# A change to a kernel

A Trainium2 kernel in raw Bass. Each change is traced through the code before it is run; then its result is given, and at the end why.

## The inputs

From the reference program:

~~~python
D_MODEL = 1024
BATCH = 1
SEQ = 512
DEPTH = 1
CHUNK = 64
N_PREV_CHUNKS = 8
BAND_CHUNKS = N_PREV_CHUNKS + 1
N_HEADS = 16
HEAD_DIM = 64
D_ATTN = N_HEADS * HEAD_DIM
D_CONV = D_MODEL
CONV_WIDTH = 3
MAX_REL = 256
D_FF = 4 * D_MODEL
N_BRANCHES = 2
EPS = 1e-6
NEG_INF = -1e30
Q_BLOCK = 128
SB_WIDTH = D_MODEL // 2
SB_HEAD_DIM = 64
SB_HEADS = SB_WIDTH // SB_HEAD_DIM
ML_WIDTH = D_MODEL - SB_WIDTH
ML_HEADS = 4
ML_HEAD_DIM = ML_WIDTH // ML_HEADS
MIX_WIDTH = SB_WIDTH + ML_WIDTH
CONV_WIDTH_2 = 4
IN_SIZES = (SB_WIDTH, SB_WIDTH, SB_WIDTH, 2 * ML_WIDTH, ML_WIDTH, ML_WIDTH, ML_HEADS, ML_HEADS)
IN_WIDTH = 3 * SB_WIDTH + 4 * ML_WIDTH + 2 * ML_HEADS
PEER_HEADS = 8
PEER_NKEYS = 128
PEER_EXPERTS = PEER_NKEYS * PEER_NKEYS
PEER_TOPK = 16
PEER_QDIM = 256
PEER_HALF = PEER_QDIM // 2
PEER_TOKEN_BLOCK = 128
N_MOD = 6
_drawn_inputs = setup_inputs
def setup_inputs(seed=0):
    out = dict(first_inputs(seed))
    for name, value in second_inputs(seed + 1).items():
        if name != "x":
            out[name + "_2"] = value
    return out
def setup_inputs(seed=0):
    import zlib
    import numpy as np
    out = dict(_drawn_inputs(seed))
    spreads = {}
    factors = {'q_norm_g': 7.044,
     'k_norm_g': 8.0,
     'conv_b': 3.798,
     'b_gate': 7.142,
     'g_norm1_2': 7.891,
     'b_igate_2': 64.0,
     'b_fgate_2': 3.47,
     'g_q_sb_2': 8.0,
     'g_k_sb_2': 8.0,
     'g_out_sb_2': 45.507,
     'g_out_ml_2': 29.055,
     'g_norm2_2': 12.988}
    for name, (base, spread) in spreads.items():
        noise = np.random.default_rng([zlib.crc32(name.encode()), seed]).standard_normal(out[name].shape)
        drawn = base * np.exp(spread * noise) if base else spread * noise
        out[name] = __import__('jax').numpy.asarray(drawn.astype(out[name].dtype))
    for name, factor in factors.items():
        out[name] = (out[name] * factor).astype(out[name].dtype)
    return out
~~~

## The kernel

This version passes the check below. Parts that the changes do not touch are left out, as marked.

~~~python
from contextlib import ExitStack
import concourse.bass as bass
from concourse import mybir
F32 = mybir.dt.float32
U32 = mybir.dt.uint32
ACT = mybir.ActivationFunctionType
ALU = mybir.AluOpType
AX = mybir.AxisListType
S, D, P = 512, 1024, 128
T, HALVES, TT = 256, 2, 2
KT = D // P
EPS = 1e-6
# ... lines 13 to 16 left out
NML, HDML = 4, 128
SBW = NH2 * HD2
# ... lines 19 to 23 left out
LAX = {"skip_group_check": True}
COLS = {}
# ... lines 26 to 32 left out
(CG, XC, BG, GC, GA, CP, Q1, K1, V1, AP_, WO, UP, DN, ADA, Q2, K2, V2, VM, QKM, OM, WO2, PQ) = range(22)
COUNT = {CG: 4, XC: 4, BG: 4, GC: 4, GA: 4, CP: 4, Q1: 4, K1: 4, V1: 4, AP_: 4, WO: 4, UP: 16, DN: 16, ADA: 24,
         Q2: 2, K2: 2, V2: 2, VM: 2, QKM: 4, OM: 2, WO2: 4, PQ: 8}
WHERE = {CG: ("w_in", 4096), XC: ("w_in", 5120), BG: ("w_in", 3072), Q1: ("w_in", 0), K1: ("w_in", 1024),
# ... lines 37 to 58 left out
ADA_EARLY, ADA_FIRST = 18, 6
def evacuates(n):
    _, kind, i = SEQ[n]
# ... lines 62 to 106 left out
BUF, TIMES, BEFORE = {}, {}, {}
# ... lines 108 to 119 left out
    _, kind, i = SEQ[n]
    return 8 * FILL1.index(kind) + 2 * i + t
def build(nc, a, out):
    ctx = ExitStack()
    with ctx:
        def sb(name, shape, dt=F32):
            return ctx.enter_context(nc.sbuf_tensor(name, shape, dt))
        def sem(name):
            return ctx.enter_context(nc.semaphore(name))
# ... lines 129 to 132 left out
        ident = sb("ident", [P, P])
        ones_d = sb("ones_d", [P, P])
        half_sel = sb("half_sel", [P, 70])
        ml_sel = sb("ml_sel", [P, 67])
        spread = sb("spread", [P, 8, HD1])
# ... lines 138 to 140 left out
        after = sb("after", [P, P])
# ... lines 142 to 144 left out
        scr = sb("scr", [P, 4, T])
        rstd = sb("rstd", [P, T])
        spare = sb("spare", [P, 4, T])
        toep = sb("toep", [P, 2, 512])
        hroot = sb("hroot", [P, T])
# ... lines 150 to 156 left out
        w_if = sb("w_if", [P, KT, 2 * NML])
# ... lines 158 to 178 left out
        PS = ctx.enter_context(nc.psum_tensor("PS", [P, 8, 512], F32))
        PSF = PS[:, :, :].rearrange("p b n -> p (b n)")
# ... lines 181 to 188 left out
        X = [units(0, 8), units(64, 8)]
        GA_ = [units(64, 8), units(0, 8)]
        H = units(8, 8)
        PROB = rows_of(72, 4, 512)
# ... lines 193 to 199 left out
        QS, KS, VS, VL, KM, QM = units(16, 4), units(20, 4), rows_of(24, TT, SBW), rows_of(28, TT, SBW), units(32, 4), units(36, 4)
        KS0, VS0, VL0, KM0 = units(40, 4), rows_of(44, TT, SBW), rows_of(48, TT, SBW), units(52, 4)
        OMT = units(56, 4)
        QKR = rows_of(72, 8, T + 3)
        SBB = [(60, 64, 67.5, 72, 75.5), (60, 0, 3.5, 72, 75.5)]
        def mixed(m):
            return QS[:, m, :] if m < 4 else H[:, m - 4, :]
        QUERY = units(16, 8)
# ... lines 208 to 215 left out
        UV = [uv0[:, r, :] for r in range(NUV0)] + [ringf[:, r * 2 * D:(r + 1) * 2 * D] for r in range(NRING)]
# ... lines 217 to 219 left out
        PROBT = [scr, spare]
# ... lines 221 to 225 left out
        def sb_bufs(hf):
            n = ncausal(hf)
            neg, z0, z1, a0, a1 = (flat(u, n) for u in SBB[hf])
            return neg, [z0, z1], [a0, a1, scr[:, :, :].rearrange("p a t -> p (a t)")[:, 0:n]]
# ... lines 230 to 233 left out
        def col(name, k=0):
            return par[:, COLS[name] + k:COLS[name] + k + 1]
# ... lines 236 to 241 left out
        sq_done, ms_done, rt_done, rr_done, hb_done, hn_done = (sem(n) for n in (
            "sq_done", "ms_done", "rt_done", "rr_done", "hb_done", "hn_done"))
# ... lines 244 to 257 left out
        ml_qk, ml_bc, ml_arg, ml_exp, ml_em, ml_p, ml_mm, ml_abs, ml_max, ml_rec, ml_y, mixed_gain = (sem(n) for n in (
            "ml_qk", "ml_bc", "ml_arg", "ml_exp", "ml_em", "ml_p", "ml_mm", "ml_abs", "ml_max", "ml_rec", "ml_y",
            "mixed_gain"))
# ... lines 261 to 268 left out
            eng.wait_ge(tile_done, 2 * PE_BLOCK[n] + t + 1)
        def evac_wait(eng, n, t):
            eng.wait_ge(evac[LANE[n][t]], LANE_NO[n][t] + 1)
        def out_tile(n, t):
# ... lines 273 to 278 stand in the diff
            elif on_pe(e):
                eng.wait_ge(moe_mm, PE_NO[e] + 1)
            else:
                eng.wait_ge(acc_done, e + 1 - PE_NO[e])
        block = ctx.enter_context(nc.Block())
        @block.sync
        def _(sp):
            def toeplitz(hf, h):
# ... lines 287 to 291 left out
                src = a["rel_pad"].tensor
                sp.dma_start(toep[0:64, h % 2, 64:w], bass.AP(src, h * 640 + 64, [[1, 64], [1, w - 64]]))\
                    .then_inc(toep_loaded[h % 2], 16)
                sp.dma_start(toep[64:128, h % 2, 0:w], bass.AP(src, h * 640 + 64, [[1, 64], [1, w]]))\
# ... lines 296 to 312 left out
            for n in range(NB):
                hf, kind, i = SEQ[n]
                if (hf, kind, i) == (0, XC, 0):
                    sp.dma_start(w_if[:, :, :], a["w_if"].rearrange("p (k g) -> p k g", g=2 * NML)).then_inc(w_if_loaded, 16)
# ... lines 317 to 333 left out
                if (hf, kind, i) == (0, PQ, 0):
# ... lines 335 to 337 left out
                    sp.wait_ge(hn_done, 24)
                    sp.dma_start(kv_dram, flat(20, 16 * T)).then_inc(kv_stored, 16)
                if (kind, i) == (PQ, 0):
                    sp.wait_ge(mixed_gain, 4 * (hf + 1))
# ... lines 342 to 348 left out
        def _(gp):
            gp.memset(ones_d[:, :], 1.0 / D).then_inc(consts, 1)
            gp.memset(epsc[:, :], EPS).then_inc(consts, 1)
            gp.memset(half_sel[:, :], 0.0).then_inc(consts, 1)
            gp.memset(ml_sel[:, :], 0.0).then_inc(consts, 1)
            gp.memset(spread[:, :, :], 0.0).then_inc(consts, 1)
            gp.memset(ident[:, :], 0.0).then_inc(consts, 1)
# ... lines 356 to 360 left out
            gp.memset(half_sel[0:64, 6:7], 1.0 / HD1).then_inc(consts, 1)
            gp.memset(half_sel[64:128, 7:8], 1.0 / HD1).then_inc(consts, 1)
            gp.wait_ge(consts, 12)
            gp.memset(ml_sel[:, 3:4], 1.0 / HDML).then_inc(consts, 1)
# ... lines 365 to 405 left out
        def _(pe):
            def expert_steps():
                yield
                for g in range(1, NG + 1):
                    for s in range(*GROUPS[g - 1]):
                        if on_pe(s):
# ... lines 412 to 418 left out
                            for j in range(2):
                                mm = pe.matmul(PS[:, 6 + j, :], diag[:, n % 4, :], UV[BUF[s]][:, D + 512 * j:D + 512 * j + 512],
                                               start=begins, stop=ends, **LAX)
                            mm.then_inc(moe_mm, 1)
                    yield
            experts_pe = expert_steps()
            def weights_block(n, moving, token_major=False, first=True, last=True, fresh=None, single=False, steps=True):
                pe.wait_ge(w_loaded[n % NRING], 16 * (n // NRING + 1))
                for t in range(2):
                    if first and LANE_NO[n][t]:
                        pe.wait_ge(evac[LANE[n][t]], LANE_NO[n][t])
                    for k in range(KT):
# ... lines 431 to 434 left out
                        if token_major:
                            mm = pe.matmul(out_tile(n, t), mv[:, t * P:(t + 1) * P], w,
                                           start=first and k == 0, stop=last and k == KT - 1)
                        else:
                            mm = pe.matmul(out_tile(n, t), w[:, t * P:(t + 1) * P], mv,
# ... lines 440 to 442 left out
                    mm.then_inc(tile_done, 1)
# ... lines 444 to 453 left out
            def h(k):
                return H[:, k, :]
            def rms(a_):
                for k in range(KT):
# ... lines 458 to 491 stand in the diff
                for t in range(2):
                    evac_wait(pe, NO[hf, V1, 2], t)
                    evac_wait(pe, NO[hf, V1, 3], t)
                for i in range(4):
                    for t in range(2):
                        evac_wait(pe, NO[hf, BG, i], t)
                pe.wait_ge(hn_done, 32 * hf + 16)
                def scores(*items):
# ... lines 500 to 502 left out
                    for own in range(1 - hf, 2):
                        for i in items:
# ... lines 505 to 507 left out
                            if own:
                                pe.matmul(PS[:, i % 3, T * hf:T * hf + w], q, k_[o:o + HD1, hd // 2, 0:w],
                                          start=hf == 0, stop=True, **LAX).then_inc(s_mm, 1)
                            else:
                                pe.matmul(PS[:, i % 3, 0:T], q, K[0][o:o + HD1, hd // 2, :], start=True, stop=True, **LAX)
                def transposes(i):
# ... lines 514 to 517 left out
                    for kt in range(qt + 1):
                        mm = pe.transpose(PS[:, 3 + i % 2, kt * P:(kt + 1) * P], PROB[:, i % 4, kt * P:(kt + 1) * P],
                                          ident[:, :])
                    mm.then_inc(p_xpose, 1)
                def values(pair):
# ... lines 523 to 526 left out
                    for kt in range(n_kt):
                        vv = V[0][:, kt, :] if hf and kt < 2 else v[:, kt - 2 * hf, :]
                        c0 = P if kt == 2 * hf + 1 else 0
                        for odd in range(2):
                            hd, o = 2 * pair + odd, HD1 * odd
                            mm = pe.matmul(PS[o:o + HD1, 5, c0:T], vv[:, hd * HD1:(hd + 1) * HD1], PROBT[odd][:, kt, c0:T],
                                           start=kt == 0, stop=kt == n_kt - 1, **LAX)
                            if kt == n_kt - 1:
                                mm.then_inc(pv_mm, 1)
# ... lines 536 to 557 left out
            def stick_breaking(hf):
                _, _, ab = sb_bufs(hf)
                base, nkt, R0 = NH2 * hf, 2 * hf + 2, 1024
                def logits(c):
# ... lines 562 to 564 left out
                    for kt in range(nkt):
                        at, qs = causal(hf, kt)
                        k_ = KS0[o:o + HD2, c // 2, kt * P:(kt + 1) * P] if hf and kt < 2 else \
                            KS[o:o + HD2, c // 2, (kt - 2 * hf) * P:(kt - 2 * hf + 1) * P]
                        mm = pe.matmul(PSF[:, at], k_, QS[o:o + HD2, c // 2, qs], start=kt % 2 == 0, stop=True, **LAX)
                    mm.then_inc(z_mm, 1)
                def sums(c):
# ... lines 572 to 575 left out
                    for kt in range(nkt):
                        at, qs = causal(hf, kt)
                        mm = pe.matmul(PSF[:, R0 + at.start:R0 + at.stop], tri[:, :], a_[:, at],
                                       start=kt % 2 == 0, stop=True, **LAX)
                        for k2 in range(kt + 1, nkt):
                            at2, qs2 = causal(hf, k2)
                            mm = pe.matmul(PSF[:, R0 + at.start + qs2.start - qs.start:R0 + at.stop], ones_1[:, 0:P],
                                           a_[:, at2], start=False, stop=True, **LAX)
                    mm.then_inc(r_mm, 1)
                def values(c):
# ... lines 586 to 589 left out
                    for kt in range(nkt):
                        at, qs = causal(hf, kt)
                        vv = VS0[:, kt, :] if hf and kt < 2 else VS[:, kt - 2 * hf, :]
                        mm = pe.matmul(PS[o:o + HD2, 4 + pair % 2, qs],
                                       vv[:, c * HD2:(c + 1) * HD2], ab[c % 3][:, at],
                                       start=kt == 0, stop=kt == nkt - 1, **LAX)
                    mm.then_inc(y_mm, 1)
# ... lines 597 to 609 left out
            def mlstm(hf):
                _, _, ab = sb_bufs(hf)
                base, nkt = NML * hf, 2 * hf + 2
# ... lines 613 to 615 left out
                def scores(e):
# ... lines 617 to 619 left out
                    sel = ident[0:NML, e:e + 1].broadcast_to([NML, P])
                    pe.matmul(PS[:, 2, 0:T], sel, row_c, start=True, stop=True)
                    pe.matmul(PS[:, 3, 0:T], sel, row_f, start=True, stop=True).then_inc(ml_bc, 1)
# ... lines 623 to 626 left out
                    for kt in range(nkt):
                        at, qs = causal(hf, kt)
                        k_ = KM0[:, e, kt * P:(kt + 1) * P] if hf and kt < 2 else \
                            KM[:, e, (kt - 2 * hf) * P:(kt - 2 * hf + 1) * P]
                        mm = pe.matmul(PSF[:, at], k_, QM[:, e, qs], start=kt % 2 == 0, stop=True, **LAX)
                    mm.then_inc(ml_qk, 1)
                def values(e):
# ... lines 634 to 636 left out
                    for kt in range(nkt):
                        at, qs = causal(hf, kt)
                        vv = VL0[:, kt, :] if hf and kt < 2 else VL[:, kt - 2 * hf, :]
                        pe.matmul(PS[:, 4 + e % 2, qs], vv[:, e * HDML:(e + 1) * HDML], ab[e % 2][:, at],
                                  start=kt == 0, stop=kt == nkt - 1, **LAX)
                    for kt in range(nkt):
                        at, qs = causal(hf, kt)
                        mm = pe.matmul(PS[:, 4 + e % 2, T + qs.start:2 * T], ones_1[:, 0:P], ab[e % 2][:, at],
                                       start=kt == 0, stop=kt == nkt - 1, **LAX)
                    mm.then_inc(ml_mm, 1)
                scores(0)
                for e in range(NML):
                    if e + 1 < NML:
                        scores(e + 1)
                    values(e)
                pe.wait_ge(ml_y, NML * (hf + 1))
# ... lines 653 to 673 stand in the diff
                attention(hf)
                plain(hf, AP_, lambda k: Q[:, k, :])
                pe.wait_ge(merged_done, 8 * (hf + 1))
                plain(hf, WO, lambda k: GCM[:, k, :])
                def modulation(i):
                    pe.wait_ge(ada_acc, KT * (i + 1))
                    for t in range(2):
                        pe.matmul(PS[:, 5, 2 * i + t:2 * i + t + 1], ada_sums[:, i, t * P:(t + 1) * P], ones_1[:, 0:1],
# ... lines 682 to 700 left out
                    pe.wait_ge(mod_done, 1)
                    for i in range(ADA_EARLY, COUNT[ADA]):
                        modulation(i)
                plain(hf, QKM, h, fresh=KT * (4 * hf + 2))
                m = 0
# ... lines 706 to 728 stand in the diff
                        evac_wait(pe, NO[hf, V2, i], t)
                if hf:
                    pe.wait_ge(kv_loaded, 16)
                pe.wait_ge(gate_row, 8 * hf + 2)
                stick_breaking(hf)
                pe.wait_ge(z_in, NH2 * (hf + 1))
                pe.wait_ge(gate_row, 8 * hf + 8)
                for kt in range(TT):
                    mm = pe.transpose(PS[:, 0, kt * NML:(kt + 1) * NML], row_b[:, kt * P:(kt + 1) * P], ident[0:NML, 0:NML])
                mm.then_inc(b_xpose, 1)
                for i in range(2):
                    for t in range(2):
# ... lines 741 to 750 stand in the diff
                rms(4 * hf + 3)
                pe.wait_ge(sub_loaded, 16 * (hf + 1))
                def side_scores(m):
                    evac_wait(pe, NO[hf, PQ, m // 2], m % 2)
                    if m >= 2:
                        pe.wait_ge(sc_done, 16 * hf + m - 1)
                    for tt in range(TT):
                        mm = pe.matmul(PS[:, 4 + m % 2, tt * P:(tt + 1) * P], QUERY[:, m % 8, tt * P:(tt + 1) * P],
                                       SUBT[:, m, :], start=True, stop=True, **LAX)
                    mm.then_inc(sc_mm, 1)
# ... lines 761 to 775 left out
                for g in range(8):
                    src, tt, part = H if g < 4 else X[hf], g % 4 // 2, g % 2
                    if g >= 2:
                        pe.wait_ge(tok_copy, 10 * hf + g - 1)
                    for j in range(4):
                        mm = pe.transpose(PS[:, 4 + g % 2, j * P:(j + 1) * P],
                                          src[:, 4 * part + j, tt * P:(tt + 1) * P], ident[:, :])
                    mm.then_inc(tok_xpose, 1)
                if hf == 0:
                    for g in range(2):
                        pe.wait_ge(tok_copy, 7 + g)
                        for j in range(4):
                            k = 40 + 4 * g + j
                            mm = pe.matmul(PS[:, 4 + g, j * P:(j + 1) * P], mod[:, k:k + 1].broadcast_to([P, P]),
                                           ident[:, :], start=True, stop=True, **LAX)
                        mm.then_inc(tok_xpose, 1)
# ... lines 792 to 798 left out
        def _(act):
# ... lines 800 to 839 left out
            def rms_squares(a_, src, ready):
                ready_for(ACT.Sqrt)
                for k in range(KT):
# ... lines 843 to 845 left out
                    act.activation(scr[:, k % 4, :], src[:, k, :], ACT.Square).then_inc(rms_sq, 1)
# ... lines 847 to 865 left out
            def head_root(hf, which):
                at = 32 * hf + 8 * which
# ... lines 868 to 940 left out
            def half(hf):
# ... lines 942 to 957 left out
                for i in range(16):
                    n = NO[hf, UP, i]
                    for t in range(2):
# ... lines 961 to 964 left out
                        act.activation(u, u, ACT.Square).then_inc(relu_sq, 1)
# ... lines 966 to 994 left out
                act.activation(row_a, row_a, ACT.Ln, bias=ones_1[0:NML, 0:1]).then_inc(gate_act, 1)
# ... lines 996 to 998 left out
                act.wait_ge(ms_done, 32 * hf + 24)
# ... lines 1000 to 1011 left out
                for c in range(NH2):
# ... lines 1013 to 1019 left out
                    dst = VL[:, t, BW * i:BW * i + BW] if kind == VM else OMT[:, 2 * i + t, :]
# ... lines 1021 to 1023 left out
                    elif hf:
                        owe(1)
                    settle()
                for j in range(4):
                    evac_wait(act, NO[hf, OM, j // 2], j % 2)
                    act.activation(OMT[:, j, :], OMT[:, j, :], ACT.Tanh, scale=0.5).then_inc(om_tanh, 1)
                nkt, mb = 2 * hf + 2, NML * hf
                act.wait_ge(y_mm, NH2 * (hf + 1))
                def ml_exps(e):
# ... lines 1033 to 1035 left out
                    act.activation(scr[:, e % 2, :], PS[:, 3, 0:T], ACT.Exp, scale=-1.0).then_inc(ml_em, 1)
# ... lines 1037 to 1039 left out
                for e in range(NML):
                    if e + 1 < NML:
                        ml_exps(e + 1)
                    act.wait_ge(ml_mm, mb + e + 1)
                    if e >= 2:
                        act.wait_ge(ml_y, mb + e - 1)
# ... lines 1046 to 1055 stand in the diff
                def score_copy(m):
                    act.wait_ge(sc_mm, 16 * hf + m + 1)
                    act.activation(SCORES.rearrange("p (t m) n -> p t m n", m=16)[:, :, m, :],
                                   PS[:, 4 + m % 2, 0:T].rearrange("p (t n) -> p t n", n=NK),
                                   ACT.Copy).then_inc(sc_done, 1)
# ... lines 1061 to 1079 left out
                for g in range(8 if hf else 10):
# ... lines 1081 to 1085 left out
                    act.activation(dst, PS[:, 4 + g % 2, :], ACT.Copy).then_inc(tok_copy, 1)
# ... lines 1087 to 1100 left out
        def _(dve):
            square = [P, TOPK, TOPK]
            def routing(item):
# ... lines 1104 to 1108 left out
                dve.tensor_tensor(cand.rearrange("p (i j) -> p i j", j=TOPK), side_v[0].unsqueeze(2).broadcast_to(square),
                                  side_v[1].unsqueeze(1).broadcast_to(square), ALU.add).then_inc(cand_done, 1)
# ... lines 1111 to 1127 left out
                dve.tensor_tensor(oh, pos[:, :, :].rearrange("p s k -> p (s k)").unsqueeze(2).broadcast_to([P, 32, 16]),
                                  iota16[:, :].unsqueeze(1).broadcast_to([P, 32, 16]), ALU.is_equal).then_inc(picked, 1)
                dve.wait_ge(picked, 5 * item + 3)
                keys = lists_i[:, 32 * it:32 * it + 32].rearrange("p (s i) -> p s i", s=2)
                dve.tensor_tensor(oh4, oh4, keys.unsqueeze(2).broadcast_to([P, 2, TOPK, 16]), ALU.mult).then_inc(picked, 1)
# ... lines 1133 to 1135 left out
                dve.scalar_tensor_tensor(experts[:, 16 * it:16 * it + 16], picks[:, 0, :], float(NK), picks[:, 1, :],
                                         ALU.mult, ALU.add).then_inc(routed, 1)
# ... lines 1138 to 1164 left out
            def accumulate(g):
                dve.wait_ge(coef_done, g + 1)
                for s in range(*GROUPS[g]):
                    if not on_pe(s):
# ... lines 1169 to 1172 left out
                        if n == (s // NSLOT) * NSLOT - PE_NO[s // NSLOT * NSLOT]:
                            dve.tensor_scalar(acc[:, :], v, c, None, ALU.mult).then_inc(acc_done, 1)
                        else:
                            dve.wait_ge(acc_done, n)
                            dve.scalar_tensor_tensor(acc[:, :], v, c, acc[:, :], ALU.mult, ALU.add).then_inc(acc_done, 1)
            def finish(t):
# ... lines 1179 to 1187 left out
                dve.tensor_tensor(acc[:, :], acc[:, :], gate2[:, :], ALU.mult).then_inc(fin_a, 1 if shared else 2)
# ... lines 1189 to 1224 left out
            def rms_scale(a_, src, gain):
                dve.wait_ge(rms_rec, a_ + 1)
                for k in range(KT):
                    dve.scalar_tensor_tensor(H[:, k, :], src[:, k, :], gain(k), rstd[:, :], ALU.mult, ALU.mult)\
                        .then_inc(h_done, 1)
            def rms_modulate(a_, g, src):
                n0 = KT * (2 * (a_ // 4) + g)
                dve.wait_ge(rms_rec, a_ + 1)
                for k in range(KT):
                    dve.scalar_tensor_tensor(H[:, k, :], src[:, k, :], gs[:, g, k:k + 1], rstd[:, :],
                                             ALU.mult, ALU.mult).then_inc(h_pre, 1)
                    dve.wait_ge(h_pre, n0 + k + 1)
                    dve.tensor_scalar(H[:, k, :], H[:, k, :], mod[:, 24 * g + k:24 * g + k + 1], None, ALU.add)\
                        .then_inc(h_done, 1)
# ... lines 1239 to 1247 stand in the diff
                base = 2 * NH1 * hf
                def biased(i):
                    hd, qt = divmod(i, TT)
                    w = (2 * hf + qt + 1) * P
# ... lines 1252 to 1255 left out
                    dve.scalar_tensor_tensor(PROB[:, i % 4, 0:w], PS[:, i % 3, 0:w], HD1 ** -0.5,
                                             toep[:, hd % 2, w - 1::-1], ALU.mult, ALU.add).then_inc(s_biased, 1)
# ... lines 1258 to 1267 left out
                def y_copy(pair):
                    dve.wait_ge(pv_mm, NH1 * hf + 2 * pair + 2)
                    dve.tensor_copy(Q[:, pair, :], PS[:, 5, 0:T]).then_inc(y_done, 1)
                def fill_tile(j):
                    kind, i, t = FILL1[j // 8], j % 8 // 2, j % 2
                    n = NO[hf, kind, i]
                    if kind == CP:
                        tile_wait(dve, n, t)
                        evac_wait(dve, NO[hf, GC, i], t)
                        dve.scalar_tensor_tensor(GCM[:, j % 8, :], GCM[:, j % 8, :], 1.0, out_tile(n, t),
                                                 ALU.add, ALU.mult).then_inc(evac_sem(n, t), 1)
                biased(0)
                biased(1)
                for i in range(N_ITEMS + 1):
# ... lines 1282 to 1289 left out
                    for j in filled(i):
                        if j % 2:
                            tick(hf, FILL1[j // 8], j % 8 // 2)
                        elif hf and j in MORE:
                            next(experts_dve)
                y_copy(7)
            def half(hf):
# ... lines 1297 to 1300 left out
                def modulation(kind):
                    for _, i in zip(range(N_ADA[kind]), ada):
                        n, ac = NO[0, ADA, i], ada_sums[:, i, :]
                        dve.wait_ge(w_loaded[n % NRING], 16 * (n // NRING + 1))
                        dve.tensor_scalar(ac, ring[:, n % NRING, 0, :], silu_c[:, 0:1], None, ALU.mult).then_inc(ada_acc, 1)
                        for k in range(1, KT):
                            dve.wait_ge(ada_acc, KT * i + k)
                            dve.scalar_tensor_tensor(ac, ring[:, n % NRING, k, :], silu_c[:, k:k + 1], ac, ALU.mult, ALU.add)\
                                .then_inc(ada_acc, 1)
                def mod_part(g):
                    c0, c1 = ((0, 2 * ADA_EARLY), (2 * ADA_EARLY, 48))[g]
                    dve.wait_ge(ada_mm, c1)
                    dve.tensor_tensor(mod[:, c0:c1], PS[:, 5, c0:c1], par[:, COLS["b_ada"] + c0:COLS["b_ada"] + c1], ALU.add)\
                        .then_inc(mod_done, 1)
                    dve.wait_ge(mod_done, g + 1)
                    gain = COLS[("norm1_2", "norm2_2")[g]]
                    dve.scalar_tensor_tensor(gs[:, g, :], mod[:, 24 * g + 8:24 * g + 16], 1.0, par[:, gain:gain + 8],
                                             ALU.add, ALU.mult).then_inc(gain_done, 1)
# ... lines 1319 to 1323 left out
                only_ticks(hf, Q1)
                for which, kind, tiles, gain in ((0, K1, Q, "q_g"), (1, V1, K[hf], "k_g")):
                    for i in range(4):
                        if i == 1:
# ... lines 1328 to 1335 stand in the diff
                    dve.memset(UC[:, :, 0:2], 0.0).then_inc(carried, 1)
                else:
                    dve.wait_ge(x_stored, 16)
                    dve.tensor_copy(UC[:, :, 0:2], ucarry[:, :, :]).then_inc(carried, 1)
# ... lines 1340 to 1342 left out
                for i in range(4):
                    n = NO[hf, XC, i]
                    for t in range(2):
# ... lines 1346 to 1348 left out
                        dve.tensor_tensor(u, out_tile(n, t), u, ALU.mult).then_inc(evac_sem(n, t), 1)
# ... lines 1350 to 1357 left out
                for i in range(4):
                    n = NO[hf, BG, i]
                    for t in range(2):
                        j = 2 * i + t
                        c, at = tmp[:, j % 2, :], 8 * hf + j
# ... lines 1363 to 1365 left out
                        dve.tensor_scalar(c, UC[:, j, 2:T + 2], col("conv_w", 16 + j), col("conv_b", j), ALU.mult, ALU.add)\
                            .then_inc(conv_a, 1)
                        dve.wait_ge(conv_a, 2 * at + 1)
                        dve.scalar_tensor_tensor(c, UC[:, j, 1:T + 1], col("conv_w", 8 + j), c, ALU.mult, ALU.add)\
                            .then_inc(conv_a, 1)
                        dve.wait_ge(conv_a, 2 * at + 2)
                        dve.scalar_tensor_tensor(c, UC[:, j, 0:T], col("conv_w", j), c, ALU.mult, ALU.add).then_inc(conv_b, 1)
                        dve.wait_ge(conv_b, at + 1)
                        tile_wait(dve, n, t)
                        dve.tensor_tensor(YC[hf][:, j, :], out_tile(n, t), c, ALU.mult).then_inc(evac_sem(n, t), 1)
# ... lines 1376 to 1389 left out
                for i in range(4):
                    n = NO[hf, WO, i]
                    for t in range(2):
                        tile_wait(dve, n, t)
                        dve.scalar_tensor_tensor(x[:, 2 * i + t, :], out_tile(n, t), 0.5, x[:, 2 * i + t, :],
                                                 ALU.mult, ALU.add).then_inc(evac_sem(n, t), 1)
# ... lines 1396 to 1421 left out
                def conv(j):
                    i, t = divmod(j, 2)
                    c, at = tmp[:, j % 2, :], 4 * (8 * hf + j)
# ... lines 1425 to 1427 left out
                    dve.tensor_scalar(c, QKR[:, j, 3:T + 3], col("conv_w_2", 24 + j), None, ALU.mult).then_inc(conv2, 1)
                    for back in (1, 2, 3):
                        dve.wait_ge(conv2, at + back)
                        dve.scalar_tensor_tensor(c, QKR[:, j, 3 - back:T + 3 - back], col("conv_w_2", 8 * (3 - back) + j), c,
                                                 ALU.mult, ALU.add).then_inc(conv2, 1)
                def silu(j):
                    dve.wait_ge(tanh_qk, 8 * hf + j + 1)
                    dst = (QM if j < 4 else KM)[:, j % 4, :]
                    dve.scalar_tensor_tensor(dst, dst, 1.0, tmp[:, j % 2, :], ALU.add, ALU.mult).then_inc(silu_qk, 1)
# ... lines 1437 to 1449 left out
                dve.memset(neg, 0.0).then_inc(neg_done, 1)
                dve.wait_ge(neg_done, 5 * hf + 1)
                for j in range(2):
                    c0 = T * (2 * hf + j)
# ... lines 1454 to 1465 stand in the diff
                    if part == 0:
                        dve.wait_ge(gate_act, 3 * hf + 3)
                        dve.wait_ge(gate_row, at + 2)
                        dve.scalar_tensor_tensor(row_f, row_f, 0.0, row_a, ALU.min, ALU.subtract).then_inc(gate_row, 1)
                        dve.wait_ge(gate_row, at + 3)
                        dve.tensor_tensor_scan(row_a, ones_1[0:NML, :], row_f, carry[:, 0:1] if hf else 0.0,
                                               ALU.mult, ALU.add).then_inc(gate_row, 1)
                    if part == 1:
                        dve.wait_ge(gate_row, at + 4)
                        dve.tensor_tensor(row_b, row_b, row_a, ALU.subtract).then_inc(gate_row, 1)
                        dve.wait_ge(gate_row, at + 5)
                        dve.tensor_tensor_scan(row_c, row_b, row_b, carry[:, 1:2] if hf else 0.0, ALU.max, ALU.max)\
                            .then_inc(gate_row, 1)
                    if part == 2:
                        dve.wait_ge(gate_row, at + 6)
# ... lines 1481 to 1484 left out
                    if part == 3:
                        dve.wait_ge(carried, 6)
                        dve.wait_ge(gate_row, at + 7)
                        dve.tensor_scalar(row_c, row_c, -1.0, None, ALU.mult).then_inc(gate_row, 1)
                dve.wait_ge(neg_done, 5 * hf + 3)
                def logits_in(c):
# ... lines 1491 to 1493 left out
                    dve.scalar_tensor_tensor(zb[c % 2], PSF[:, 0:ncol], HD2 ** -0.5, neg, ALU.mult, ALU.add).then_inc(z_in, 1)
# ... lines 1495 to 1497 left out
                def y_copy(pair):
                    dve.wait_ge(y_mm, base + 2 * pair + 2)
                    dve.tensor_copy(mixed(pair), PS[:, 4 + pair % 2, 0:T]).then_inc(y2_copy, 1)
# ... lines 1501 to 1503 left out
                for c in range(NH2):
# ... lines 1505 to 1516 left out
                    elif hf:
# ... lines 1518 to 1520 left out
                dve.tensor_copy(b_cols[:, 2 * hf:2 * hf + 2, :], PS[:, 0, 0:TT * NML].rearrange("p (t h) -> p t h", h=NML))\
                    .then_inc(b_copy, 1)
                mb = NML * hf
                for j in range(2):
                    c0 = T * (2 * hf + j)
                    dve.tensor_copy(neg[:, c0:c0 + P], after[:, :]).then_inc(neg_done, 1)
                dve.wait_ge(neg_done, 5 * hf + 5)
                dve.wait_ge(b_copy, hf + 1)
                def ml_weights(e):
# ... lines 1530 to 1532 left out
                    for kt in range(nkt):
                        at, qs = causal(hf, kt)
                        dve.scalar_tensor_tensor(zb[e % 2][:, at], PS[:, 2, qs], b_cols[:, kt, e:e + 1], neg[:, at],
                                                 ALU.add, ALU.add).then_inc(ml_arg, 1)
                def ml_product(e):
# ... lines 1538 to 1541 left out
                    dve.scalar_tensor_tensor(ab[e % 2], PSF[:, 0:ncol], 0.25 * HDML ** -0.5, zb[e % 2], ALU.mult, ALU.mult)\
# ... lines 1543 to 1545 left out
                for i in range(4):
                    dve.wait_ge(om_tanh, 4 * hf + i + 1)
                    dve.tensor_scalar(OMT[:, i, :], OMT[:, i, :], 0.5, 0.5, ALU.mult, ALU.add).then_inc(om_done, 1)
                for e in range(NML):
                    if e + 1 < NML:
                        ml_weights(e + 1)
                        ml_product(e + 1)
                    den = scr[:, 2 + e % 2, :]
                    dve.wait_ge(ml_abs, mb + e + 1)
                    dve.tensor_tensor(den, den, scr[:, e % 2, :], ALU.max).then_inc(ml_max, 1)
                    dve.wait_ge(ml_max, mb + e + 1)
                    dve.reciprocal(den, den).then_inc(ml_rec, 1)
# ... lines 1558 to 1568 stand in the diff
                        j = 2 * i + t
                        tile_wait(dve, n, t)
                        dve.scalar_tensor_tensor(x[:, j, :], out_tile(n, t), mod[:, 16 + j:17 + j], x[:, j, :],
                                                 ALU.mult, ALU.add).then_inc(evac_sem(n, t), 1)
                    tick(hf, WO2, i)
                rms_inverse(4 * hf + 3)
                rms_modulate(4 * hf + 3, 1, x)
                for m in range(16):
                    for tt in range(TT):
                        j, at = 16 * tt + m, 5 * (32 * hf + TT * m + tt)
# ... lines 1579 to 1582 left out
                        dve.wait_ge(top_done, at + 1)
                        dve.max_index(i8[:, 0:8], v8[:, 0:8], sc).then_inc(top_done, 1)
                        dve.wait_ge(top_done, at + 2)
                        dve.match_replace(sc, v8[:, 0:8], sc, NEG).then_inc(top_done, 1)
                        dve.wait_ge(top_done, at + 3)
                        dve.max(v8[:, 8:16], sc).then_inc(top_done, 1)
                        dve.wait_ge(top_done, at + 4)
# ... lines 1590 to 1598 left out
                if hf == 0:
                    rms_inverse(4)
                    dve.wait_ge(tok_xpose, 4)
                    rms_scale(4, X[1], lambda k: col("norm1", k))
                    dve.wait_ge(tok_copy, 10)
            dve.wait_ge(par_loaded, 16)
            dve.tensor_scalar(half_b[:, :], par[:, COLS["b_gate"]:COLS["b_gate"] + 16], 0.5, None, ALU.mult).then_inc(halved, 1)
            dve.wait_ge(consts, 20)
            rms_inverse(0)
            rms_scale(0, X[0], lambda k: col("norm1", k))
# ... lines 1609 to 1617 left out
def kernel(**inputs):
# ... lines 1619 to 1625 left out
    def lay_block(kind, i):
        name, c0 = WHERE[kind]
# ... lines 1628 to 1663 left out
~~~

## The check

Each version is built for the chip and then run in the instruction-level simulator with its race detector on. The run must end, and the outputs must be finite and agree with the reference within bounds. A version can fail by a data race, a semaphore race, a deadlock, NaN or inf, wrong values, a read of memory that it has not written, or a refusal by the build. The simulator fills memory that was never written with NaN and refuses most reads of bytes that still belong to an earlier tile.

## Change 1, to the kernel above

~~~diff
--- before.py
+++ after.py
@@ -273,6 +273,12 @@
             return PS[:, LANE_BANK[LANE[n][t]], 0:T]
         def evac_sem(n, t):
             return evac[LANE[n][t]]
+        def spread_at(which, j, odd):
+            if which == 3:
+                return 4 * odd + j, 0
+            return 4 + 2 * odd, 0
+        def mixed_square(j, odd):
+            return (spare if odd else scr)[:, j, :]
         def consumed(eng, e):
             if e < 0:
                 eng.wait_ge(stored, 16 * -e)
@@ -458,34 +464,32 @@
                     pe.wait_ge(rms_sq, KT * a_ + k + 1)
                     pe.matmul(PS[:, 4, 0:T], ones_d[:, :], scr[:, k % 4, :], start=k == 0, stop=k == KT - 1)\
                         .then_inc(rms_mm, 1)
-            def head_mean(hf, which, i):
-                m = 32 * hf + 8 * which + i
-                pe.wait_ge(sq_done, m + 1)
-                if which == 3 and i >= 4:
-                    sel = ml_sel[:, 3 - i % 4:67 - i % 4]
-                else:
-                    sel = half_sel[:, 6 - 2 * (i % 4):70 - 2 * (i % 4)]
-                o = 64 * (i // 4)
-                if i == 0 and which:
+            def head_means(hf, which, j):
+                at = 32 * hf + 8 * which + 2 * j
+                if j == 0 and which:
                     pe.wait_ge(rt_done, 4 * hf + which)
-                pe.matmul(PS[o:o + 64, 5, 0:T], sel, scr[:, m % 4, :], start=i % 4 == 0, stop=i % 4 == 3, **LAX)\
-                    .then_inc(ms_done, 1)
-            def head_spread(hf, which, i):
-                m = 32 * hf + 8 * which + i
-                if i == 0:
+                pe.wait_ge(sq_done, at + 2)
+                for odd in range(2):
+                    if which == 3 and odd:
+                        sel = ml_sel[:, 3 - j:67 - j]
+                    else:
+                        sel = half_sel[:, 6 - 2 * j:70 - 2 * j]
+                    src = mixed_square(j, odd) if which == 3 else scr[:, 2 * (j % 2) + odd, :]
+                    pe.matmul(PS[64 * odd:64 * odd + 64, 5, 0:T], sel, src, start=j == 0, stop=j == 3, **LAX)\
+                        .then_inc(ms_done, 1)
+            def head_spreads(hf, which, j):
+                if j == 0:
                     pe.wait_ge(rr_done, 4 * hf + which + 1)
-                b, c0 = (i % 4, 0) if which == 3 else (4, T * (i % 2))
-                if which == 3 and i >= 4:
-                    pe.wait_ge(hn_done, m - 3)
-                if which < 3 and i >= 2 and i % 2 == 0:
-                    pe.wait_ge(hn_done, m)
-                o = 64 * (i // 4)
-                if which == 3 and i >= 4:
-                    sel = ident[o:o + 64, o + i % 4:o + i % 4 + 1].broadcast_to([64, P])
-                else:
-                    sel = spread[o:o + 64, 2 * (i % 4):2 * (i % 4) + 2, :].rearrange("p a b -> p (a b)")
-                pe.matmul(PS[:, b, c0:c0 + T], sel, hroot[o:o + 64, :], start=True, stop=True, **LAX)\
-                    .then_inc(hb_done, 1)
+                if which < 3 and j:
+                    pe.wait_ge(hn_done, 32 * hf + 8 * which + 2 * j)
+                for odd in range(2):
+                    o, (b, c0) = 64 * odd, spread_at(which, j, odd)
+                    if which == 3 and odd:
+                        sel = ident[o:o + 64, o + j:o + j + 1].broadcast_to([64, P])
+                    else:
+                        sel = spread[o:o + 64, 2 * j:2 * j + 2, :].rearrange("p a b -> p (a b)")
+                    pe.matmul(PS[:, b, c0:c0 + T], sel, hroot[o:o + 64, :], start=True, stop=True, **LAX)\
+                        .then_inc(hb_done, 1)
             def attention(hf):
                 k_, v = K[hf], V[hf]
                 base = 2 * NH1 * hf
@@ -653,21 +657,20 @@
             def half(hf):
                 for i in range(4):
                     for t in weights_block(NO[hf, Q1, i], h, fresh=4 * hf * KT if i == 0 else None):
-                        if hf and 2 * i + t == 1:
+                        if hf and 2 * i + t == 2:
                             pe.wait_ge(tok_copy, 10)
-                        if 2 * i + t:
-                            head_mean(hf, 0, 2 * i + t - 1)
+                        if i and t == 0:
+                            head_means(hf, 0, i - 1)
                 for which, kind in ((0, K1), (1, V1)):
                     for i in range(4):
                         for t in weights_block(NO[hf, kind, i], h, token_major=kind == V1):
                             j = 2 * i + t
                             if j == 0:
-                                head_mean(hf, which, 7)
-                            elif kind == K1:
-                                head_mean(hf, 1, j - 1)
+                                head_means(hf, which, 3)
+                            elif kind == K1 and t == 0:
+                                head_means(hf, 1, i - 1)
                             if 3 <= j < 7:
-                                head_spread(hf, which, 2 * j - 6)
-                                head_spread(hf, which, 2 * j - 5)
+                                head_spreads(hf, which, j - 3)
                 plain(hf, CG, h)
                 plain(hf, XC, h)
                 plain(hf, BG, h)
@@ -706,23 +709,20 @@
                 for kind in (Q2, K2, V2):
                     for i in range(2):
                         for _ in weights_block(NO[hf, kind, i], h, token_major=kind == V2):
-                            if 1 <= m <= 8:
-                                head_mean(hf, 2, m - 1)
+                            if m in (2, 4, 6, 8):
+                                head_means(hf, 2, m // 2 - 1)
                             if m >= 10:
-                                head_spread(hf, 2, 2 * m - 20)
-                                head_spread(hf, 2, 2 * m - 19)
+                                head_spreads(hf, 2, m - 10)
                             m += 1
                 pe.wait_ge(w_if_loaded, 16)
-                head_spread(hf, 2, 4)
-                head_spread(hf, 2, 5)
+                head_spreads(hf, 2, 2)
                 for k in range(KT):
                     for g in range(2):
-                        mm = pe.matmul(PS[32 * g:32 * g + NML, 6 + g, 0:T], w_if[:, k, g * NML:(g + 1) * NML], H[:, k, :],
+                        mm = pe.matmul(PS[32 * g:32 * g + NML, 7, 0:T], w_if[:, k, g * NML:(g + 1) * NML], H[:, k, :],
                                        start=k == 0, stop=k == KT - 1, **LAX)
                         if k == KT - 1:
                             mm.then_inc(gate_mm, 1)
-                head_spread(hf, 2, 6)
-                head_spread(hf, 2, 7)
+                head_spreads(hf, 2, 3)
                 pe.wait_ge(hn_done, 32 * hf + 24)
                 for i in range(2):
                     for t in range(2):
@@ -741,10 +741,10 @@
                         evac_wait(pe, NO[hf, VM, i], t)
                         evac_wait(pe, NO[hf, OM, i], t)
                 mlstm(hf)
-                for i in range(8):
-                    head_mean(hf, 3, i)
-                for i in range(8):
-                    head_spread(hf, 3, i)
+                for j in range(4):
+                    head_means(hf, 3, j)
+                for j in range(4):
+                    head_spreads(hf, 3, j)
                 pe.wait_ge(hn_done, 32 * hf + 32)
                 pe.wait_ge(mixed_gain, 4 * (hf + 1))
                 plain(hf, WO2, mixed)
@@ -1046,10 +1046,9 @@
                     act.activation(scr[:, 2 + e % 2, :], PS[:, 4 + e % 2, T:2 * T], ACT.Abs).then_inc(ml_abs, 1)
                 ready_for(ACT.Sqrt)
                 act.wait_ge(ml_y, NML * (hf + 1))
-                for m in range(8):
-                    if m >= 4:
-                        act.wait_ge(ms_done, 32 * hf + 24 + m - 3)
-                    act.activation(scr[:, m % 4, :], mixed(m), ACT.Square).then_inc(sq_done, 1)
+                for j in range(4):
+                    for odd in range(2):
+                        act.activation(mixed_square(j, odd), mixed(j + 4 * odd), ACT.Square).then_inc(sq_done, 1)
                 head_root(hf, 3)
                 only_ticks(hf, WO2)
                 rms_squares(4 * hf + 3, X[hf], lambda k: evac_wait(act, NO[hf, WO2, k // 2], k % 2))
@@ -1239,9 +1238,9 @@
             def head_inverse(hf, which):
                 dve.wait_ge(rt_done, 4 * hf + which + 1)
                 dve.reciprocal(hroot[:, :], hroot[:, :]).then_inc(rr_done, 1)
-            def head_scale(hf, which, i, tile, gain):
-                b, c0 = (i % 4, 0) if which == 3 else (4, T * (i % 2))
-                dve.wait_ge(hb_done, 32 * hf + 8 * which + (i if which == 3 else i | 1) + 1)
+            def head_scale(hf, which, j, odd, tile, gain):
+                b, c0 = spread_at(which, j, odd)
+                dve.wait_ge(hb_done, 32 * hf + 8 * which + 2 * j + 1 + (odd if which == 3 else 1))
                 dve.scalar_tensor_tensor(tile, tile, gain, PS[:, b, c0:c0 + T],
                                          ALU.mult, ALU.mult).then_inc(hn_done, 1)
             def attention(hf):
@@ -1328,8 +1327,8 @@
                             head_inverse(hf, which)
                         for j in (2 * i, 2 * i + 1):
                             if 3 <= j < 7:
-                                head_scale(hf, which, 2 * j - 6, tiles[:, 2 * j - 6, :], col(gain))
-                                head_scale(hf, which, 2 * j - 5, tiles[:, 2 * j - 5, :], col(gain))
+                                head_scale(hf, which, j - 3, 0, tiles[:, 2 * j - 6, :], col(gain))
+                                head_scale(hf, which, j - 3, 1, tiles[:, 2 * j - 5, :], col(gain))
                         tick(hf, kind, i)
                         modulation(kind)
                 if hf == 0:
@@ -1454,12 +1453,12 @@
                     dve.tensor_copy(neg[:, c0:c0 + P], strict[:, :]).then_inc(neg_done, 1)
                 tick(hf, V2, 0)
                 for m in range(8):
-                    head_scale(hf, 2, m, (QS if m < 4 else KS)[:, m % 4, :], col("q_g_2" if m < 4 else "k_g_2"))
+                    head_scale(hf, 2, m // 2, m % 2, (QS if m < 4 else KS)[:, m % 4, :], col("q_g_2" if m < 4 else "k_g_2"))
                     if m == 3:
                         tick(hf, V2, 1)
                 for g, row in enumerate((row_b, row_f)):
                     dve.wait_ge(gate_mm, 2 * hf + g + 1)
-                    dve.tensor_scalar(row, PS[32 * g:32 * g + NML, 6 + g, 0:T],
+                    dve.tensor_scalar(row, PS[32 * g:32 * g + NML, 7, 0:T],
                                       par[32 * g:32 * g + NML, COLS["b_i"] + g:COLS["b_i"] + g + 1], None, ALU.add).then_inc(gate_row, 1)
                 at = 8 * hf
                 def gate_rows(part):
@@ -1558,11 +1557,11 @@
                     dve.wait_ge(ml_rec, mb + e + 1)
                     dve.tensor_tensor(mixed(4 + e), PS[:, 4 + e % 2, 0:T], den, ALU.mult).then_inc(ml_y, 1)
                 head_inverse(hf, 3)
-                for m in range(8):
-                    head_scale(hf, 3, m, mixed(m), col("g_out_sb", m))
-                    if m >= 4:
-                        dve.wait_ge(hn_done, 32 * hf + 25 + m)
-                        dve.tensor_tensor(mixed(m), mixed(m), OMT[:, m - 4, :], ALU.mult).then_inc(mixed_gain, 1)
+                for j in range(4):
+                    head_scale(hf, 3, j, 0, mixed(j), col("g_out_sb", j))
+                    head_scale(hf, 3, j, 1, mixed(j + 4), col("g_out_ml", j))
+                    dve.wait_ge(hn_done, 32 * hf + 26 + 2 * j)
+                    dve.tensor_tensor(mixed(j + 4), mixed(j + 4), OMT[:, j, :], ALU.mult).then_inc(mixed_gain, 1)
                 for i in range(4):
                     n = NO[hf, WO2, i]
                     for t in range(2):
~~~

### Trace

**1. Hunks in order.**
- Helpers: `spread_at` gives banks j and 4+j for which 3, otherwise 4 and 6 at column 0. `mixed_square` gives `scr` or `spare`, slot j.
- PE `head_means`, `head_spreads`: two items per call; bank 5, `hroot`; `sq_done`, `rt_done`, `rr_done`, `hn_done`, `ms_done`, `hb_done`.
- PE `half`: means called at t == 0, the `tok_copy` 10 wait moved to tile 2, spreads j-3.
- PE second layer: means at m = 2, 4, 6, 8; spreads at m = 10, 11, then 2 and 3 around the gates; gates move from banks 6 and 7 to bank 7.
- PE tail: four mean pairs, four spread pairs.
- ACT: squares go to `scr`/`spare`, without `ms_done` waits.
- DVE `head_scale` and its three callers; gate read from bank 7; gains `g_out_sb` and `g_out_ml`.

**2. Do the means land in rows that the spreads read?** `half_sel` is nonzero at columns 6 and 7, so `half_sel[:, 6 - 2 * j:70 - 2 * j]` fills rows 2j and 2j+1 of the half at 64*odd. The spread takes `spread[o:o + 64, 2 * j:2 * j + 2, :]` with the same o and j. Item 2j+odd is now at half odd, pair j; before it was at half i//4, pair i%4. For j = 0, 1, 2, 3 the rows are 0-1, 2-3, 4-5, 6-7, the same eight per half as before. For which 3 odd, `ml_sel[:, 3 - j:67 - j]` puts its column 3 in row 64+j, and `ident[o:o + 64, o + j:o + j + 1]` picks 64+j. Consistent.

**3. Does one half's start clear the other's sum in bank 5?** The Trainium skill's PSUM page says a first matmul clears its bank only on the 32-partition quadrants it writes. Odd 0 owns quadrants 0-1, odd 1 owns 2-3; each starts at j = 0 and ends at j = 3. Nothing is cleared across.

**4. Squares, which < 3.** Source `scr[:, 2 * (j % 2) + odd, :]` is item 2j+odd modulo 4: j = 0 uses 0, 1; j = 1 uses 2, 3; j = 3 uses 2, 3. The ACT writer lines are left out; the removed PE form read `scr[:, m % 4, :]`, so the slots read are unchanged. `sq_done` at+2 covers both items.
Can pairing starve ACT? Reusing a slot for item 4 needs the mean of item 0. Pair 0 is issued after tile 2; pair 1 (items 2, 3) after tile 4; pair 3 after the next kind's tile 0. The wait for item 2i-1 comes after tile 2i, exactly where the removed call for it stood. Item 7's square needs mean 3, which pair 1 issues at tile 4. No cycle arises from the printed lines.

**5. `tok_copy` 10.** In half 1 the wait moves to tile 2, and the first `head_means` is now also at tile 2, following the wait. Bank 5 stays protected against the ACT copies.

**6. Spreads, which 0 and 1.** Tiles j = 3..6 give pairs 0..3. Pair 0 waits `rr_done`; pair 1 waits `hn_done` +2, pair 3 waits +6, so both banks are consumed before reuse. DVE waits `hb_done` at 2j+2, both matmuls of the pair. DVE issues `head_inverse` for which 1 after the scales of which 0, so the queue order there is unchanged from pair 3 to the next pair 0. The K = 64 operands sit in different row tiles and now write banks 4 and 6, avoiding the same-bank row-tile case of the skill's PSUM page.

**7. Is bank 6 free at that time?** `LANE_BANK` is left out. The removed gate matmuls wrote bank 6 while V2 tiles could still be pending, their `evac_wait`s coming later, which indicates that V2's lanes avoid banks 6 and 7. It does not prove the same for K1, V1 and CG: if CG used bank 6 it would meet pair 3 before the `hn_done` 16 wait. Expert matmuls also use `PS[:, 6 + j, :]`; the old half-1 gates rule out an accumulation left open at the gate point, but `on_pe` is left out and K1/V1 in half 1 is not settled. This remains the open risk.

**8. Second layer.** Means at m = 2, 4, 6, 8 wait for items through 1, 3, 5, 7; spread pairs at m = 10, 11, then 2, gates, 3. Pair 2 waits `hn_done` +4, and DVE reaches four scales before `tick(hf, V2, 1)`, as before. Pair 3 waits +6, produced by scales of pair 2, which need only `hb_done` +6. No cycle.

**9. Gates in bank 7.** g = 0 writes partitions 0-3, g = 1 writes 32-35: different quadrants, so interleaved k = 0 starts do not clear each other. Could DVE read g = 0 while PE writes g = 1 in the same bank? DVE first runs all eight `head_scale`s; the last pair needs `hb_done` 32hf+24, issued after both gate chains, and matmuls complete in program order. Both chains are finished. Pair 2 odd may still be pending in bank 6, which the gates no longer touch. The later VM/OM use of bank 7 comes after `pe.wait_ge(gate_row, 8 * hf + 2)`, and bank 6 after `hn_done` 24.

**10. Squares, which 3.** ACT writes `scr[:, j]` and `spare[:, j]` once each, so dropping the slot wait loses no ordering among these eight. Old contents: `scr` 0-1 (exp) and 2-3 (abs, den) were last read by DVE before `ml_y`, and `act.wait_ge(ml_y, NML * (hf + 1))` stands first. `spare` is PROBT[1], finished in attention; any further alias of `spare` is in left-out lines. After this, `rms_squares` writes `scr` behind `head_root`, which needs all means. Pair j waits `sq_done` 24+2j+2; ACT's order is j0 even, j0 odd, and so on. Agreed.

**11. Spreads, which 3.** Even goes to banks 0-3, odd to 4-7. Bank 5 at j = 1 odd overwrites the means: was the root taken? `rr_done` follows `rt_done`, after ACT's read of bank 5. Banks 4 and 5 held mLSTM values, read before `ml_y`. Banks 6 and 7 held VM/OM tiles, covered by the `evac_wait`s ahead of `mlstm(hf)`. Each bank is written once, so the missing `hn_done` waits are unnecessary; WO2 follows `hn_done` 32hf+32.

**12. DVE at which 3.** `hb_done` is 2j+1+odd above the base: 1, 2, ..., 8. `hn_done` after pair j is 24+2j+2 = 26+2j, matching the wait. `mixed_gain` gets four. Gain for mixed(j+4) was `col("g_out_sb", m)`, m = 4..7; now `col("g_out_ml", j)`. COLS is filled in left-out lines, so the key's existence and place cannot be shown. The old offset 4 is consistent with a following four-column entry.

**13. Weighing.** Rows, counts, slots and row-tile placement agree, and no printed line produces a fault. The riskiest new access is the spread into bank 6 during V1; inside the pairs it is closed by `pe.wait_ge(hn_done, 32 * hf + 8 * which + 2 * j)`, while lane overlap rests on the indirect evidence of step 7. The forecast is a pass, with a race or wrong values over bank 6 as the next possibility.

Verdict before the run: it passes the check (chance of passing: 77 in 100).

### Result

The version passed the check. It also gave the right result on a Trainium2 chip.

## Why change 1 passed

A near version failed with a data race:

~~~text
PsumBankConflict: PSUM bank conflict (core 0): PE WRITE(PS) and the earlier DVE READ(PS) both use PSUM bank 4, partitions 0-31, and nothing orders them: the earlier instruction is DVE instruction #54 and engine PE is only synchronized with DVE instructions through #53.
[cut]
~~~

From that version to this one:

~~~diff
--- before.py
+++ after.py
@@ -277,5 +277,5 @@
             if which == 3:
                 return 4 * odd + j, 0
-            return 4 + 2 * odd, T * (j % 2)
+            return 4 + 2 * odd, 0
         def mixed_square(j, odd):
             return (spare if odd else scr)[:, j, :]
@@ -481,6 +481,6 @@
                 if j == 0:
                     pe.wait_ge(rr_done, 4 * hf + which + 1)
-                if which < 3 and j >= 2:
-                    pe.wait_ge(hn_done, 32 * hf + 8 * which + 2 * j - 2)
+                if which < 3 and j:
+                    pe.wait_ge(hn_done, 32 * hf + 8 * which + 2 * j)
                 for odd in range(2):
                     o, (b, c0) = 64 * odd, spread_at(which, j, odd)
~~~

The change could most easily have broken in `head_spreads`, where PE writes the next pair into a bank that DVE may still be reading through `head_scale`. In this version, for `which < 3`, pair j ≥ 1 first runs `pe.wait_ge(hn_done, 32 * hf + 8 * which + 2 * j)`. That count is reached only when all scales of pairs 0 to j-1 have finished, so banks 4 and 6 have been read.

The near version gave pairs alternate columns, `T * (j % 2)`. It waited only from j = 2, for `2 * j - 2`, as if other columns were separate storage. Pair 1 then had no `hn_done` wait, and pair 2 waited only for pair 0. The message reports a PE write and a DVE read in bank 4, partitions 0-31, with PE synchronized through DVE #53 but not #54. Likely #53 is the reciprocal that raises `rr_done`, #54 the even scale of pair 0, and the PE write pair 1's; the message does not name the pair.

The deciding rule is in the message and the Trainium skill's PSUM page: two engines must be ordered by bank and quadrant, whatever the columns. By that page the near version would risk a collision on the chip too (not run).

The kernel before the change also used alternate columns, but waited `hn_done` m at each even i ≥ 2, which covers every earlier scale.

The trace in hindsight. Step 6 decided it: pair 1 waits `hn_done` +2, pair 3 +6, and both banks are consumed before reuse. Step 13 quotes the same line, though it puts the risk at bank 6; the near run failed at bank 4, which that line guards equally. 

Step 7 rested on the left-out `LANE_BANK` and `on_pe`. Steps 9 and 11 placed VM/OM tiles in banks 6 and 7, also from unseen lane banks. Step 12 left the `g_out_ml` key and place in `COLS` open, and step 10 left further aliases of `spare`. The pass settles these for the checker, and the chip gave the right result in its run; it does not print the bank assignment itself.

To carry over. When a change regroups PSUM writes that another engine reads, check that each write waits for every earlier read of that bank and quadrant; alternate column halves of one bank are not double buffering between engines.
